# A change to a kernel

A Trainium2 kernel in Tile. Each change is traced through the code before it is run; then its result is given, and at the end why.

## The inputs

From the reference program:

~~~python
D_MODEL = 1024
BATCH = 1
SEQ = 256
DEPTH = 2
CHUNK = 64
N_MIXERS = 2
N_CONV_LAYERS = (DEPTH + 1) // 2
N_RET_LAYERS = DEPTH // 2
CONV_WIDTH = 31
RET_HEADS = 4
RET_QK_DIM = D_MODEL
RET_V_DIM = 2 * D_MODEL
RET_HEAD_QK = RET_QK_DIM // RET_HEADS
RET_HEAD_V = RET_V_DIM // RET_HEADS
ROPE_BASE = 10000.0
N_GROUPS = 4
EXPERTS_PER_GROUP = 8
N_EXPERTS = N_GROUPS * EXPERTS_PER_GROUP
TOP_K_IN_GROUP = 2
EXPERT_FF = D_MODEL // 2
DEEPNORM_ALPHA = (2.0 * DEPTH) ** 0.25
DEEPNORM_BETA = (8.0 * DEPTH) ** -0.25
LN_EPS = 1e-5
kernel_name = "hybrid_conv_retention_hmoe_deepnorm"
_drawn_inputs = setup_inputs
def setup_inputs(seed: int = 0) -> dict:
    key = jax.random.key(seed)
    ks = jax.random.split(key, 26)
    D, F = D_MODEL, EXPERT_FF
    nrm = jax.random.normal
    f32 = jnp.float32
    x = nrm(ks[0], (BATCH, SEQ, D), f32)
    offset = jax.random.randint(ks[1], (BATCH, 1), 0, 4096, dtype=jnp.int32)
    positions = (offset + jnp.arange(SEQ, dtype=jnp.int32)[None, :]).astype(jnp.int32)
    Lc, Lr = N_CONV_LAYERS, N_RET_LAYERS
    return {
        "x": x,
        "positions": positions,
        "conv_w_pw1": nrm(ks[2], (Lc, D, 2 * D), f32) * D ** -0.5,
        "conv_b_pw1": nrm(ks[3], (Lc, 2 * D), f32) * 0.02,
        "conv_w_dw": nrm(ks[4], (Lc, CONV_WIDTH, D), f32) * CONV_WIDTH ** -0.5,
        "conv_b_dw": nrm(ks[5], (Lc, D), f32) * 0.02,
        "conv_ln_g": 1.0 + 0.05 * nrm(ks[6], (Lc, D), f32),
        "conv_ln_b": nrm(ks[7], (Lc, D), f32) * 0.02,
        "conv_w_pw2": nrm(ks[8], (Lc, D, D), f32) * D ** -0.5 * DEEPNORM_BETA,
        "conv_b_pw2": nrm(ks[9], (Lc, D), f32) * 0.02,
        "ret_w_qkvg": nrm(ks[10], (Lr, D, 2 * RET_QK_DIM + 2 * RET_V_DIM), f32) * D ** -0.5,
        "ret_gn_g": 1.0 + 0.05 * nrm(ks[11], (Lr, RET_V_DIM), f32),
        "ret_gn_b": nrm(ks[12], (Lr, RET_V_DIM), f32) * 0.02,
        "ret_w_o": nrm(ks[13], (Lr, RET_V_DIM, D), f32) * RET_V_DIM ** -0.5 * DEEPNORM_BETA,
        "ln1_g": 1.0 + 0.05 * nrm(ks[14], (DEPTH, D), f32),
        "ln1_b": nrm(ks[15], (DEPTH, D), f32) * 0.02,
        "ln2_g": 1.0 + 0.05 * nrm(ks[16], (DEPTH, D), f32),
        "ln2_b": nrm(ks[17], (DEPTH, D), f32) * 0.02,
        "moe_w_grp": nrm(ks[18], (DEPTH, D, N_GROUPS), f32) * D ** -0.5,
        "moe_b_grp": nrm(ks[19], (DEPTH, N_GROUPS), f32) * 0.01,
        "moe_w_route": nrm(ks[20], (DEPTH, D, N_EXPERTS), f32) * D ** -0.5,
        "moe_b_route": nrm(ks[21], (DEPTH, N_EXPERTS), f32) * 0.01,
        "moe_w_gate": nrm(ks[22], (DEPTH, N_EXPERTS, D, F), f32) * D ** -0.5,
        "moe_w_up": nrm(ks[23], (DEPTH, N_EXPERTS, D, F), f32) * D ** -0.5,
        "moe_w_down": nrm(ks[24], (DEPTH, N_EXPERTS, F, D), f32) * F ** -0.5 * DEEPNORM_BETA,
    }
def setup_inputs(seed=0):
    import zlib
    import numpy as np
    out = dict(_drawn_inputs(seed))
    spreads = {}
    factors = {'conv_b_pw1': 5.773,
     'conv_b_dw': 4.317,
     'conv_ln_g': 3.234,
     'conv_ln_b': 6.319,
     'conv_b_pw2': 3.246,
     'ret_gn_g': 4.44,
     'ret_gn_b': 8.0,
     'moe_b_grp': 8.0,
     'moe_b_route': 6.7}
    for name, (base, spread) in spreads.items():
        noise = np.random.default_rng([zlib.crc32(name.encode()), seed]).standard_normal(out[name].shape)
        drawn = base * np.exp(spread * noise) if base else spread * noise
        out[name] = __import__('jax').numpy.asarray(drawn.astype(out[name].dtype))
    for name, factor in factors.items():
        out[name] = (out[name] * factor).astype(out[name].dtype)
    return out
~~~

## The kernel

This version passes the check below. Parts that the changes do not touch are left out, as marked.

~~~python
import math
from collections import deque
from contextlib import ExitStack
import concourse.bass as bass
import concourse.tile as tile
from concourse import mybir
from concourse.masks import make_identity
from concourse._compat import with_exitstack
F32 = mybir.dt.float32
F32R = mybir.dt.float32r
BF = mybir.dt.bfloat16
I32 = mybir.dt.int32
AF = mybir.ActivationFunctionType
OP = mybir.AluOpType
AX = mybir.AxisListType
P = 128
D = 1024
T = 256
KT = 8
DEPTH = 2
NE = 32
FF = 512
CAP = 64
CW = 31
NH = 4
VD = 2048
ALPHA = (2.0 * DEPTH) ** 0.25
EPS = 1e-5
RING = 12
OVER_AT = 22
T4 = 9
SPLIT = 4
PAIRED = 14
WARM = [11, 8, 8, 0, 2, 0, 2, 3]
YB = 2
TAPS_PE = [2, 2, 2, 2, 2, 2, 2, 14]
TAPS_POOL = [11, 12, 11, 8, 12, 11, 12, 7]
NCC = 262
GT = 5
DG = 2
RW = 2 * DEPTH * KT
GATED_AT = 12
DKN = 384
class Weights:
    def __init__(self, nc, ringp, splitp, pieces):
        self.nc, self.ringp, self.splitp, self.pieces = nc, ringp, splitp, pieces
        self.loaded = 0
        self.tiles, self.parts = {}, {}
        self.order = [2 * i + j for i, (_, sp) in enumerate(pieces) if sp for j in range(2)]
        self.nsplit = 0
        self.nused = 0
        self.at = 0
        self.between = []
        self.stop = len(pieces)
    def load(self, n=1):
        for _ in range(n):
            if self.loaded == len(self.pieces):
                return
            src = self.pieces[self.loaded][0]
            t = self.ringp.tile([P, 2048], F32, tag="ring", name=f"w{self.loaded}")
            if isinstance(src, list):
                v = t.rearrange("p (g a b) -> p g a b", g=2, b=P)
                for g in range(2):
                    self.nc.sync.dma_start(v[:, g], src[g])
                    if self.between:
                        self.between.pop(0)()
            else:
                v = t.rearrange("p (a b) -> p a b", a=src.shape[1])
                self.nc.sync.dma_start(v, src)
            self.tiles[self.loaded] = v
            self.loaded += 1
    def ahead(self, n, pool=False):
        while self.nsplit - self.nused < n and self.nsplit < len(self.order):
            u = self.order[self.nsplit]
            i, j = divmod(u, 2)
            if i >= min(self.loaded, self.stop):
                return
            w = self.tiles[i][:, 2 * j:2 * j + 2]
            hi = self.splitp.tile([P, 2, 512], F32R, tag="hi", name=f"h{u}")
            lo = self.splitp.tile([P, 2, 512], F32R, tag="lo", name=f"l{u}")
            self.nc.scalar.activation(hi, w, AF.Copy)
            (self.nc.gpsimd if pool else self.nc.vector).tensor_tensor(lo, w, hi.bitcast(F32), op=OP.subtract)
            self.parts[u] = (hi, lo)
            self.nsplit += 1
            if j:
                self.tiles.pop(i)
                self.load()
    def half(self):
        u = self.order[self.nused]
        self.nused += 1
        self.at = u // 2 + 1
        return self.parts.pop(u)
    def take(self):
        i = self.at
        self.at += 1
        return self.tiles.pop(i)
def col_pieces(w, cols, rows, split):
    v = w.rearrange("(k p) f -> p k f", p=P)
    return [(v[:, 4 * r:4 * r + 4, 512 * c:512 * c + 512], split) for c, r in zip(cols, rows)]
@with_exitstack
def trunk(ctx, tc, a, out):
    nc = tc.nc
    ET = mybir.EngineType
    V, S, G, PE = nc.vector, nc.scalar, nc.gpsimd, nc.tensor
    ctx.enter_context(tc.manual_schedule(engines={ET.PE, ET.Activation, ET.DVE, ET.Pool}))
    consts = ctx.enter_context(tc.tile_pool(name="consts", bufs=1))
    ringp = ctx.enter_context(tc.tile_pool(name="ring", bufs=RING))
    splitp = ctx.enter_context(tc.tile_pool(name="split", bufs=SPLIT))
    small = ctx.enter_context(tc.tile_pool(name="small", bufs=2))
    handp = ctx.enter_context(tc.tile_pool(name="hand", bufs=4))
    psum = ctx.enter_context(tc.tile_pool(name="psum", bufs=2, space=bass.MemoryType.PSUM))
    def acc1(name):
        return psum.tile([P, 512], F32, tag="acc", name=name, bufs=4)
    def hand(name, dt):
        return handp.tile([P, 4, T], dt, tag="hd", name=name)
    def sm1(name, dt=F32):
        return psum.tile([P, 512], dt, tag="sm", name=name, bufs=4)
    pieces = []
    pw1 = a["conv_w_pw1"][0].rearrange("(k p) f -> p k f", p=P)
    for c in range(KT):
        pieces.append(([pw1[:, :, g * D + c * P:g * D + c * P + P] for g in (1, 0)], False))
    pieces += col_pieces(a["conv_w_pw2"][0], [0, 1, 0, 1], [0, 0, 1, 1], True)
    plan = {}
    def planned(e, q, *steps):
        plan.setdefault((e, q), []).extend(steps)
    for p in range(NE // 2):
        e, both = 2 * p + 2, (2 * p, 2 * p + 1)
        planned(e - 1, 0, ("turn", e - 2))
        if p < PAIRED:
# ... lines 130 to 132 left out
            if p < PAIRED - 1:
                planned(e + 1, 0, ("down", both, 2))
                planned(e + 1, 1, ("down", both, 3), ("parts", p))
                planned(e + 2, 0, ("scatter", p))
            else:
                planned(e, 3, ("down", both, 2), ("down", both, 3))
                planned(e + 1, 0, ("parts", p))
                planned(e + 1, 2, ("scatter", p))
        else:
            if both[1] < NE - 1:
                planned(e, 0, ("turn", e - 1))
            for x in both:
                if x < NE - 2:
                    planned(x + 1, 1, ("down", (x,), 0))
                    planned(x + 1, 2, ("down", (x,), 1))
                    planned(x + 1, 3, ("down", (x,), 2))
                    planned(*((x + 2, 0) if x % 2 == 0 else (x + 1, 3)), ("down", (x,), 3))
    planned(NE - 2, 3, ("begin", 0))
    planned(NE - 1, 0, ("parts", NE // 2 - 2))
    planned(NE - 1, 2, *[("down", (NE - 2,), k) for k in (0, 1)])
    planned(NE - 1, 3, ("scatter", NE // 2 - 2), *[("down", (NE - 2,), k) for k in (2, 3)])
    planned(NE, 0, *[("down", (NE - 1,), k) for k in range(4)])
    def moe_pieces(L):
        wg = a["moe_w_gate"][L].rearrange("e (p k) f -> e p k f", k=KT)
        wu = a["moe_w_up"][L].rearrange("e (p k) f -> e p k f", k=KT)
        wd = a["moe_w_down"][L].rearrange("e (p k) f -> e p k f", k=4)
        o = []
        for e in range(NE + 1):
            for q in range(4):
                if e < NE:
                    o.append(((wg, wu)[q % 2][e, :, q // 2 * 4:q // 2 * 4 + 4, :], True))
                for step in plan.get((e, q), ()):
                    if step[0] == "down" and step[2] % 2 == 0:
                        o += [(wd[x, :, step[2]:step[2] + 2, :], False) for x in step[1]]
        return o
    pieces += moe_pieces(0)
    ends = [len(pieces)]
    pieces += col_pieces(a["ret_w_qkvg"][0], [c for c in range(12) for _ in range(2)], [0, 1] * 12, True)
    pieces += col_pieces(a["ret_w_o"][0], [0, 1] * 4, [0, 0, 1, 1, 2, 2, 3, 3], True)
    pieces += moe_pieces(1)
    ends.append(len(pieces))
    W = Weights(nc, ringp, splitp, pieces)
    cur = consts.tile([P, 2, D], F32, name="cur")
    cstk = ExitStack()
    cp = cstk.enter_context(tc.tile_pool(name="conv", bufs=1))
    pt = cp.tile([P, KT, 36], F32, name="pt")
    S.dma_start(pt, a["conv_par"])
    xT = cp.tile([P, KT, T], F32, tag="xTt", name="xT")
    def load_x(q):
        nc.sync.dma_start(xT[:, 4 * q:4 * q + 4], a["xT"][:, 4 * q:4 * q + 4])
    load_x(0)
    W.between.append(lambda: load_x(1))
    W.load(3)
    for tt in range(2):
        nc.sync.dma_start(cur[:, tt], a["x"][0, tt * P:(tt + 1) * P, :])
    cc = consts.tile([P, NCC], F32, name="cc")
    nc.sync.dma_start(cc, a["cc"])
    wrt = consts.tile([P, DEPTH, KT, 36], F32, name="wrt")
    nc.sync.dma_start(wrt, a["router_w"])
    lnr = consts.tile([RW, P], F32, name="lnr")
    nc.sync.dma_start(lnr, a["ln2_rows"])
    brt = consts.tile([1, DEPTH, 36], F32, name="brt")
# ... lines 195 to 197 left out
    slot = cc[:, 257:258]
# ... lines 199 to 201 left out
    onesb = consts.tile([P, P], BF, name="onesb")
    V.memset(onesb, 1.0)
    def warm(n, after=None):
        if not n:
            return
        ps = sm1("warm").rearrange("p (a b) -> p a b", a=4)
        if after is not None:
            PE.matmul(ps[:, 0, 0:1], onesf, after[:, 0:1], start=True, stop=True)
        for _ in range(n):
            PE.matmul(ps, onesb, onesb[:, None, :].to_broadcast([P, 4, P]), start=True, stop=True)
    warm(WARM[0])
    ident = consts.tile([P, P], F32, name="ident")
    make_identity(nc, ident)
    identb = consts.tile([P, P], BF, name="identb")
    G.tensor_copy(identb, ident)
    onesf = consts.tile([P, P], F32, name="onesf")
    G.memset(onesf, 1.0)
    epsc = consts.tile([P, 1], F32, name="epsc")
    G.memset(epsc, EPS)
    hpi = consts.tile([P, 1], F32, name="hpi")
    G.memset(hpi, math.pi / 2)
    triub = consts.tile([P, P], BF, name="triub")
    cosT = consts.tile([P, T], F32, name="cosT")
    sinT = consts.tile([P, T], F32, name="sinT")
    def cut(t):
        return [t[:, n:n + 512] for n in range(0, t.shape[1], 512)]
    def row_bcast(src, n):
        return bass.AP(tensor=src.tensor, offset=src.offset, ap=[[0, P], [1, n]])
    def spread_rows(L, o):
        for n in range(4):
            ps = sm1(f"row{L}{n}")
            for k in range(4):
                q = L * 2 * KT + n * 4 + k
                PE.matmul(ps[:, k * P:(k + 1) * P], ident[:RW, q:q + 1].to_broadcast([RW, P]), lnr, start=True, stop=True)
            S.activation(o[:, n * 512:(n + 1) * 512], ps, AF.Copy)
    def layer_stats(tt, halves, name):
        st = small.tile([P, 2, 6], F32, tag="bst", name=name + "st")
        for n in range(2):
            V.bn_stats(st[:, n], halves[n])
        mv = small.tile([P, 2], F32, tag="mv", name=name + "mv")
        V.bn_aggr(mv, st)
        std = small.tile([P, 1], F32, tag="std", name=name + "sd")
        S.activation(std, mv[:, 1:2], AF.Sqrt, bias=epsc)
        return mv, std
    def layer_norm(tt, halves, g, b, st):
        mv, std = st
        r = small.tile([P, 1], F32, tag="rst", name=f"r{tt}")
        for n in range(2):
            hs = slice(n * 512, (n + 1) * 512)
            V.scalar_tensor_tensor(cur[:, tt, hs], halves[n], mv[:, 0:1], g[n], op0=OP.subtract, op1=OP.mult)
            if n == 0:
                V.reciprocal(r, std)
        for n in range(2):
            hs = slice(n * 512, (n + 1) * 512)
            V.scalar_tensor_tensor(cur[:, tt, hs], cur[:, tt, hs], r, b[n], op0=OP.mult, op1=OP.add)
    def preload(f):
        t = small.tile([P, 1], F32, tag="pre", name="pre")
        S.activation(t, epsc, f)
    def transposes(tt, evac):
        v = cur[:, tt].rearrange("t (k p) -> t k p", p=P)
        for q in range(2):
            ps = sm1(f"tr{tt}{q}").rearrange("p (a b) -> p a b", a=4)
            for k in range(4):
                PE.transpose(ps[:, k], v[:, q * 4 + k], ident)
            evac(ps, tt, q)
# ... lines 267 to 276 left out
        def top(v, bits):
            m, ex = math.frexp(v)
            return math.ldexp(math.floor(m * 2.0 ** bits) / 2.0 ** bits, ex)
# ... lines 280 to 286 left out
        def rnd(o, i, m):
            G.tensor_scalar(o, i, m, None, op0=OP.add)
            G.tensor_scalar(o, o, m, None, op0=OP.subtract)
        def sub(part, c):
            G.tensor_scalar(tmp, part, c, None, op0=OP.mult)
            G.tensor_tensor(ang, ang, tmp, op=OP.subtract)
# ... lines 293 to 309 left out
        def finish():
            S.activation(sinT, ang, AF.Sin)
            S.activation(tmp, ang, AF.Abs)
            S.activation(cosT, tmp, AF.Sin, bias=hpi, scale=-1.0)
        return finish
    mark = {}
    def conv(front):
# ... lines 317 to 320 left out
        h = cp.tile([P, KT, T + CW - 1], F32, tag="h", name="h")
        G.memset(h[:, :, 0:CW - 1], 0.0)
        cv = cp.tile([P, KT, T], F32, name="cv")
        shift = cp.tile([P, T], F32, name="shift")
        dgs, sums, gps, ws, sqs, pws = {}, {}, {}, {}, {}, {}
        stat = sm1("stat")
        def taps(c):
            a, b = TAPS_PE[c], TAPS_PE[c] + TAPS_POOL[c]
            return range(a), range(a, b), range(b, CW)
        def tap(c, k):
            return h[:, c, k:k + T], pt[:, c, k:k + 1]
        def diags(c):
            n = TAPS_PE[c]
            dgs[c] = cp.tile([P, n, P], F32, tag=f"dg{n}", bufs=DG if n < 6 else 1, name=f"dg{c}")
            for k in range(n):
                if c < 4 or c == KT - 1:
                    V.tensor_scalar(dgs[c][:, k], ident, pt[:, c, k:k + 1], None, op0=OP.mult)
                else:
                    S.activation(dgs[c][:, k], ident, AF.Copy, scale=pt[:, c, k:k + 1])
        def pointwise(c):
            w = W.take()
            ps = sm1(f"pw1_{c}").rearrange("p (a b) -> p a b", a=2)
            for g in range(2):
                for kt in range(KT):
                    PE.matmul(ps[:, 1 - g], w[:, g, kt], xT[:, kt], start=kt == 0, stop=kt == KT - 1)
                    if g == 0 and kt == 5 and c:
                        pe_taps(c - 1)
            W.load()
            pws[c] = ps
        def sigmoid(c):
            sg = cp.tile([P, T], F32, tag="sg", name=f"sg{c}", bufs=2)
            S.activation(sg, pws[c][:, 1], AF.Sigmoid, bias=pt[:, c, 35:36])
            return sg
        def gated(c, sg):
            ps = pws.pop(c)
            V.scalar_tensor_tensor(h[:, c, CW - 1:], ps[:, 0], pt[:, c, 34:35], sg, op0=OP.add, op1=OP.mult)
        def pe_taps(c):
            sums[c] = (acc1(f"dwa{c}"), acc1(f"dwb{c}"))
            n = TAPS_PE[c]
            for k in range(n):
                PE.matmul(sums[c][0][:, :T], dgs[c][:, k], tap(c, k)[0], start=k == 0, stop=k == n - 1,
                          skip_group_check=True)
        def side_taps(c, lo, hi):
            for k in list(taps(c)[1])[lo:hi]:
                src, wk = tap(c, k)
                if c not in gps:
                    gps[c] = cp.tile([P, T], F32, tag="gp", name=f"gp{c}", bufs=2)
                    S.activation(gps[c], src, AF.Identity, bias=pt[:, c, 31:32], scale=wk)
                else:
                    t = cp.tile([P, T], F32, tag="gt", name=f"gt{c}_{k}", bufs=GT)
                    S.activation(t, src, AF.Copy, scale=wk)
                    G.tensor_tensor(gps[c], gps[c], t, op=OP.add)
        def main_taps(c, lo, hi):
            for i, k in list(enumerate(taps(c)[2]))[lo:hi]:
                src, wk = tap(c, k)
                o = sums[c][1 if i < 2 else 1 - i % 2][:, :T]
                if i:
                    V.scalar_tensor_tensor(o, src, wk, o, op0=OP.mult, op1=OP.add)
                elif c > 1:
                    V.scalar_tensor_tensor(o, src, wk, shift, op0=OP.mult, op1=OP.add)
                else:
                    V.tensor_scalar(o, src, wk, None, op0=OP.mult)
        def merge(c, part):
            V.tensor_tensor(cv[:, c], sums[c][1 - part][:, :T], cv[:, c] if part else gps[c], op=OP.add)
        def square(c):
            sqs[c] = cp.tile([P, T], F32, tag="sq", name=f"sq{c}", bufs=2)
            S.activation(sqs[c], cv[:, c], AF.Square)
        def stats(c):
            for tt in range(2):
                for i, src in enumerate((cv[:, c], sqs[c])):
                    at = tt * 2 + i
                    PE.matmul(stat[:, at:at + 1], src[:, tt * P:(tt + 1) * P], onesf[:, 0:1],
                              start=c == 0 and at == 0, stop=c == KT - 1, skip_group_check=True)
        def residual(tt):
            for n in range(2):
                PE.matmul(accs[tt][n], ident, cur[:, tt, n * 512:(n + 1) * 512], start=True, stop=False)
# ... lines 397 to 436 left out
        W.ahead(4, pool=True)
# ... lines 438 to 446 left out
        st = small.tile([P, 2, 2], F32, tag="cst", name="cst")
        V.tensor_scalar(st, stat[:, 0:4].rearrange("p (a b) -> p a b", a=2), 1.0 / D, None, op0=OP.mult)
        var = small.tile([P, 2, 2], F32, tag="cst", name="cvar")
# ... lines 450 to 456 left out
        dg = cp.tile([P, n, P], F32, tag=f"dg{n}", name="dgs")[:, 0:4].rearrange("p (i t) c -> p i t c", i=2)
        rows = sm1("rows").rearrange("p (i t) -> p i t", i=2)
        for i in (1, 0):
            for tt in range(2):
                V.tensor_scalar(dg[:, i, tt], ident, st[:, tt, i:i + 1], None, op0=OP.mult)
                PE.matmul(rows[:, i, tt * P:(tt + 1) * P], onesf, dg[:, i, tt], start=True, stop=True)
        mr = cp.tile([P, T], F32, tag="sg", name="mr", bufs=2)
        S.activation(mr, rows[:, 0], AF.Copy)
        residual(1)
        sh = cp.tile([P, KT, T], F32R, tag="xTt", name="sh")
        sl = cp.tile([P, KT, T + CW - 1], F32R, tag="h", name="sl")[:, :, 0:T]
        def split(c):
            S.activation(sh[:, c], cv[:, c], AF.Copy)
            V.tensor_tensor(sl[:, c], cv[:, c], sh[:, c].bitcast(F32), op=OP.subtract)
        def scaled(c):
            V.tensor_tensor(cv[:, c], cv[:, c], rows[:, 1], op=OP.mult)
            (V if c < 2 else G).tensor_tensor(cv[:, c], cv[:, c], mr, op=OP.add)
        for c in range(3):
            scaled(c)
# ... lines 476 to 479 left out
            if c:
                split(c - 1)
        split(KT - 1)
        project(lambda kt: sh[:, kt], lambda kt: sl[:, kt], 2, accs)
        norms(accs, cut(lg), cut(lb), "lnc", front)
        cstk.close()
    def norms(accs, lg, lb, name, front, ahead=2):
        preload(AF.Sqrt)
        st = [layer_stats(0, accs[0], f"{name}0")]
        warm(WARM[3], st[0][0])
        W.ahead(ahead, pool=True)
        layer_norm(0, accs[0], lg, lb, st[0])
        front(0)
        st.append(layer_stats(1, accs[1], f"{name}1"))
        warm(WARM[4], st[1][0])
        W.ahead(3, pool=True)
        layer_norm(1, accs[1], lg, lb, st[1])
        front(1)
        W.ahead(4)
    def halves(tt):
        return [cur[:, tt, n * 512:(n + 1) * 512] for n in range(2)]
    def project(sh, sl, nk, accs, before=None, fresh=None):
        def mm(w, kq, j, n, tts, ks):
            hi, lo = w
            for tt in tts:
                ts = slice(tt * P, (tt + 1) * P)
                o = accs[tt][n]
                for k in ks:
                    kt = kq * 4 + j * 2 + k
                    l = kt == nk * 4 - 1
                    PE.matmul(o, sh(kt)[:, ts], hi[:, k], start=tt == fresh and kt == 0, stop=False)
                    PE.matmul(o, sh(kt)[:, ts], lo[:, k], start=False, stop=False)
                    PE.matmul(o, sl(kt)[:, ts], hi[:, k], start=False, stop=l)
        both = range(2)
        for kq in range(nk):
            if before:
                before(kq)
            if kq == 0:
                w = [[W.half() for j in both] for n in both]
                for n in both:
                    mm(w[n][0], kq, 0, n, both, [0])
                mm(w[0][0], kq, 0, 0, both, [1])
                W.ahead(1)
                mm(w[0][1], kq, 1, 0, both, both)
                W.ahead(2)
                mm(w[1][0], kq, 0, 1, both, [1])
                W.ahead(3)
                mm(w[1][1], kq, 1, 1, both, both)
                W.ahead(4)
            elif kq < nk - 1:
                for n in both:
                    for j in both:
                        mm(W.half(), kq, j, n, both, both)
                        W.ahead(4)
            else:
                w = [[W.half() for j in both] for n in both]
                for tt in both:
                    for n in both:
                        for j in both:
                            mm(w[n][j], kq, j, n, [tt], both)
    def ret_front():
        x = [[hand(f"x{p}{q}", F32R) for q in range(2)] for p in "hl"]
        ps0 = {}
        def low(ps, tt, q):
            ts = slice(tt * P, (tt + 1) * P)
            V.tensor_tensor(x[1][q][:, :, ts], ps, x[0][q][:, :, ts].bitcast(F32), op=OP.subtract)
        def evac(ps, tt, q):
            S.activation(x[0][q][:, :, tt * P:(tt + 1) * P], ps, AF.Copy)
            if tt == 0:
                ps0[q] = ps
            else:
                low(ps0[q], 0, q)
                low(ps, tt, q)
        def front(tt):
            transposes(tt, evac)
        mark["x"] = x
        return front
    def retention(front):
        x = mark["x"]
        def xh(kt):
            return x[0][kt // 4][:, kt % 4]
        def xl(kt):
            return x[1][kt // 4][:, kt % 4]
        with tc.tile_pool(name="ret", bufs=1) as rp:
            for tt in range(2):
                G.tensor_scalar(cur[:, tt], cur[:, tt], ALPHA, None, op0=OP.mult)
            def t4(name, dt=F32):
                return rp.tile([P, 2, 512], dt, tag="t4", bufs=T4, name=name)
            qk = [t4(f"qk{h}").rearrange("p a (b t) -> p (a b) t", t=T) for h in range(NH)]
            dms, gns, vv, gg, yh, yl = {}, {}, {}, {}, {}, {}
            def load_head(h):
                dms[h] = rp.tile([P, DKN], F32, tag="dm", name=f"dm{h}")
                nc.sync.dma_start(dms[h], a["decay"][h])
            def load_gn(h):
                gns[h] = rp.tile([P, 2, 512], F32, tag="gn", name=f"gn{h}")
                hs = slice(h * 512, (h + 1) * 512)
                nc.sync.dma_start(gns[h][:, 0], row_bcast(a["ret_gn_g"][0, hs], 512))
                nc.sync.dma_start(gns[h][:, 1], row_bcast(a["ret_gn_b"][0, hs], 512))
            def qk_chunk(c):
                ps = [acc1(f"qk{c}{i}").rearrange("p (b t) -> p b t", b=2) for i in range(2)]
                for j in range(4):
                    hi, lo = W.half()
                    for k in range(2):
                        kt = j * 2 + k
                        for ct in range(4):
                            cs = slice(ct * P, (ct + 1) * P)
                            o = ps[ct // 2][:, ct % 2]
                            PE.matmul(o, hi[:, k, cs], xh(kt), start=kt == 0 and ct % 2 == 0, stop=False,
                                      skip_group_check=True)
                            PE.matmul(o, hi[:, k, cs], xl(kt), start=False, stop=False, skip_group_check=True)
                            PE.matmul(o, lo[:, k, cs], xh(kt), start=False, stop=kt == KT - 1, skip_group_check=True)
                    W.ahead(4)
                for i in range(2):
                    v, o = ps[i], qk[(c % 2) * 2 + i][:, c // 2 * 2:c // 2 * 2 + 2]
                    t1 = rp.tile([P, 2, T], F32, tag="on", bufs=2, name=f"ro{c}{i}")
                    V.tensor_tensor(o, v, cosT[:, None, :].to_broadcast([P, 2, T]), op=OP.mult)
                    V.tensor_tensor(t1, v, sinT[:, None, :].to_broadcast([P, 2, T]), op=OP.mult)
                    G.tensor_tensor(o[:, 0], o[:, 0], t1[:, 1], op=OP.subtract)
                    G.tensor_tensor(o[:, 1], o[:, 1], t1[:, 0], op=OP.add)
            def vg_half(ps, half):
                for j in range(2):
                    hi, lo = W.half()
                    for k in range(2):
                        kt = half * 4 + j * 2 + k
                        for tt in range(2):
                            ts = slice(tt * P, (tt + 1) * P)
                            PE.matmul(ps[tt], xh(kt)[:, ts], hi[:, k], start=kt == 0, stop=False)
                            PE.matmul(ps[tt], xh(kt)[:, ts], lo[:, k], start=False, stop=False)
                            PE.matmul(ps[tt], xl(kt)[:, ts], hi[:, k], start=False, stop=kt == KT - 1)
                    W.ahead(4)
            def scores(h):
                p = rp.tile([P, DKN], F32, tag="pT", name=f"pT{h}")
                ps = sm1(f"sc{h}")
                for jt in range(2):
                    js = slice(jt * P, (jt + 1) * P)
                    o = ps[:, 0:T] if jt == 0 else ps[:, T:T + P]
                    for d2 in range(2):
                        PE.matmul(o, qk[h][:, 2 + d2, js], qk[h][:, d2, jt * P:T], start=d2 == 0, stop=d2 == 1)
                V.tensor_tensor(p, ps[:, :DKN], dms[h], op=OP.mult)
                if h + 1 < NH:
                    load_head(h + 1)
                return p
            def attend(h, p):
                gg[h] = t4(f"gg{h}")
                for it in range(2):
                    po = sm1(f"o{h}{it}")
                    PE.matmul(po, p[:, it * P:(it + 1) * P], vv[h][:, 0], start=True, stop=it == 0)
                    if it:
                        PE.matmul(po, p[:, T:T + P], vv[h][:, 1], start=False, stop=True)
                    st = small.tile([P, 6], F32, tag="ost", name=f"ost{h}{it}")
                    V.bn_stats(st, po)
                    mv = small.tile([P, 2], F32, tag="mv", name=f"omv{h}{it}")
                    V.bn_aggr(mv, st)
                    std = small.tile([P, 1], F32, tag="std", name=f"osd{h}{it}")
# ... lines 634 to 636 left out
                    r = small.tile([P, 1], F32, tag="rst", name=f"or{h}{it}")
# ... lines 638 to 641 left out
            def gate(h, ps):
                for tt in range(2):
                    sg = rp.tile([P, 512], F32, tag="on", bufs=2, name=f"sg{h}{tt}")
                    S.activation(sg, ps[tt], AF.Silu)
                    V.tensor_tensor(gg[h][:, tt], gg[h][:, tt], sg, op=OP.mult)
            def y_tiles(h):
                yh[h], yl[h] = [t4(f"y{p}{h}", F32R).rearrange("p a (b t) -> p (a b) t", t=T) for p in "hl"]
                for tt in range(2):
                    ps = sm1(f"yt{h}{tt}").rearrange("p (a b) -> p a b", a=4)
                    for k in range(4):
                        PE.transpose(ps[:, k], gg[h][:, tt, k * P:(k + 1) * P], ident)
                    ts = slice(tt * P, (tt + 1) * P)
                    S.activation(yh[h][:, :, ts], ps, AF.Copy)
                    V.tensor_tensor(yl[h][:, :, ts], ps, yh[h][:, :, ts].bitcast(F32), op=OP.subtract)
            load_head(0)
            load_gn(0)
            for c in range(4):
                qk_chunk(c)
            p = {}
            for c in range(4, 12):
                ps = [acc1(f"vg{c}{tt}") for tt in range(2)]
                vg_half(ps, 0)
                if 0 <= c - 6 < NH:
                    attend(c - 6, p.pop(c - 6))
                if 0 <= c - 5 < NH:
                    p[c - 5] = scores(c - 5)
                if c >= 10:
                    y_tiles(c - 10)
                vg_half(ps, 1)
                if c < 8:
                    vv[c - 4] = t4(f"vv{c - 4}")
                    for tt in range(2):
                        S.activation(vv[c - 4][:, tt], ps[tt], AF.Copy)
                else:
                    gate(c - 8, ps)
            lg, lb = [hand(f"ln1{n}", F32).rearrange("p a t -> p (a t)") for n in "gb"]
            nc.sync.dma_start(lg, row_bcast(a["ln1_g"][1], D))
            nc.sync.dma_start(lb, row_bcast(a["ln1_b"][1], D))
            accs = [[acc1(f"wo_{tt}{n}") for n in range(2)] for tt in range(2)]
            for n in range(2):
                PE.matmul(accs[1][n], ident, cur[:, 1, n * 512:(n + 1) * 512], start=True, stop=False)
            def before(kq):
                if kq in (1, 2):
                    y_tiles(kq + 1)
            project(lambda kt: yh[kt // 4][:, kt % 4], lambda kt: yl[kt // 4][:, kt % 4], NH, accs, before, fresh=0)
            rows = halves(0)
            for n in range(2):
                V.tensor_tensor(rows[n], accs[0][n], rows[n], op=OP.add)
            norms([rows, accs[1]], cut(lg), cut(lb), "lnr", front)
    def moe_front(L):
        xT = []
        def evac(ps, tt, q):
            o = xT[q][:, :, tt * P:(tt + 1) * P]
            if tt and q:
                V.tensor_copy(o, ps)
            else:
                S.activation(o, ps, AF.Copy)
        def front(tt):
            if tt == 0:
                xT.extend(hand(f"xr{L}{q}", F32) for q in range(2))
                mark["lg"] = sm1("lg")[:, 0:72].rearrange("p (a b) -> p a b", a=2)
            lgp = mark["lg"]
            PE.matmul(lgp[:, tt], onesf[0:1, :], brt[0:1, L], start=True, stop=False, skip_group_check=True)
            transposes(tt, evac)
            ts = slice(tt * P, (tt + 1) * P)
            for kt in range(KT):
                PE.matmul(lgp[:, tt], xT[kt // 4][:, kt % 4, ts], wrt[:, L, kt], start=False, stop=kt == KT - 1,
                          skip_group_check=True)
        return front
    def moe(L, next_front):
        lgp = mark["lg"]
        with tc.tile_pool(name=f"moe{L}", bufs=1) as mp:
            x1h = mp.tile([P, 2, KT, P], F32R, name="x1h")
            x1l = mp.tile([P, 2, KT, P], F32R, name="x1l")
            comb = mp.tile([P, 2, NE], F32, name="comb")
            posm = mp.tile([P, 2, NE], F32, name="posm")
            posT = mp.tile([NE, T], BF, name="posT")
            flag = mp.tile([1, 1], I32, name="flag")
            with tc.tile_pool(name=f"exp{L}", bufs=1) as ep:
                for tt in range(2):
                    v = cur[:, tt].rearrange("t (p k) -> t p k", k=KT)
                    hv = x1h[:, tt].rearrange("t k p -> t p k")
                    lv = x1l[:, tt].rearrange("t k p -> t p k")
                    S.activation(hv, v, AF.Copy)
                    G.tensor_tensor(lv, v, hv.bitcast(F32), op=OP.subtract)
                route(L, ep, lgp, comb, posm, posT, flag)
                fin = experts(L, ep, x1h, x1l, comb, posm, posT, flag)
                norms([fin[0], fin[1]], *mark["ln2"], f"lnm{L}", next_front(), 4)
    def route(L, ep, lg, comb, posm, posT, flag):
        space = ep.tile([P, 1024], F32, tag="gl", name=f"route{L}")
        used = [0]
        def words(n):
            used[0] += n
            return space[:, used[0] - n:used[0]]
        def t2(n):
            t = words(2 * n)
            return t.rearrange("p (a b) -> p a b", a=2) if n > 1 else t
        def t2b():
            return words(NE).bitcast(BF).rearrange("p (a b) -> p a b", a=2)
        def bc(x, n):
            return x[:, :, None].to_broadcast([P, 2, n])
        def first_max(x, n, is_first=OP.is_equal):
            m = t2(1)
            V.tensor_reduce(m, x, op=OP.max, axis=AX.X)
            warm(WARM[6], m)
            eq = t2(n)
            V.tensor_tensor(eq, x, bc(m, n), op=OP.is_equal)
            V.scalar_tensor_tensor(eq, eq, -64.0, iota[:, None, :n].to_broadcast([P, 2, n]), op0=OP.mult, op1=OP.add)
            f = t2(1)
            V.tensor_reduce(f, eq, op=OP.min, axis=AX.X)
            warm(WARM[7], f)
            V.tensor_tensor(eq, eq, bc(f, n), op=is_first)
            return m, eq
# ... lines 755 to 769 left out
        pp = sm1("pos")[:, 0:64].rearrange("p (a b) -> p a b", a=2)
        PE.matmul(pp[:, 0], triub, mb[:, 0], start=True, stop=True)
        PE.matmul(pp[:, 1], onesb, mb[:, 0], start=True, stop=False)
        PE.matmul(pp[:, 1], triub, mb[:, 1], start=False, stop=True)
        V.tensor_tensor(m2, m2, m1, op=OP.subtract)
        ex = t2(1)
        S.activation(ex, m2, AF.Exp)
        V.scalar_tensor_tensor(posm, pp, 1.0, mask, op0=OP.add, op1=OP.mult)
        def rest():
            pg = t2(1)
# ... lines 780 to 785 left out
            V.tensor_tensor(oh2, oh2, bc(ex, 32), op=OP.mult)
            V.tensor_tensor(comb, oh1, oh2, op=OP.add)
            posb = t2b()
            V.tensor_copy(posb, posm)
            over = t2b()
            V.tensor_scalar(over, posm, CAP + 1.0, None, op0=OP.is_ge)
            def turned():
                pt = sm1("posT", BF)
                for tt in range(2):
                    PE.transpose(pt[:NE, tt * P:(tt + 1) * P], posb[:, tt], identb)
                fp = sm1("flag")
                PE.matmul(fp[:1, 0:64], onesb[:, 0:1], over.rearrange("p a b -> p (a b)"), start=True, stop=True)
                V.tensor_copy(posT, pt[:NE, :T])
                ff = words(1)[:1]
                V.tensor_reduce(ff, fp[:1, 0:64], op=OP.add, axis=AX.X)
                V.tensor_copy(flag, ff)
            return turned
        mark["rest"] = rest
    def experts(L, ep, x1h, x1l, comb, posm, posT, flag):
        xg, gsl, gls, hs, s0, ys, ohs, gus, wds = {}, {}, {}, {}, {}, {}, {}, {}, {}
        def one_hots(pr):
            o = ep.tile([P, 2, 2, CAP], F32R, tag="oh", name=f"oh{pr}", bufs=2)
            V.tensor_tensor(o, iota1[:, None, None, :CAP].to_broadcast([P, 2, 2, CAP]),
                            posm[:, :, 2 * pr:2 * pr + 2, None].to_broadcast([P, 2, 2, CAP]), op=OP.is_equal)
            ohs[pr] = o
        def gather(pr, qs=range(4)):
            o = ohs[pr]
            if 0 in qs:
                xg[pr] = ep.tile([P, KT, 2, 2 * CAP], F32R, tag="xg", name=f"xg{pr}", bufs=2)
            x = xg[pr]
            for q in qs:
                ps = sm1(f"gp{pr}{q}").rearrange("p (k e h c) -> p k e h c", k=2, e=2, h=2)
                for k in range(2):
                    for h, src in enumerate((x1h, x1l)):
                        for tt in range(2):
                            PE.matmul(ps[:, k, :, h], src[:, tt, q * 2 + k], o[:, tt], start=tt == 0, stop=tt == 1)
                S.activation(x[:, q * 2:q * 2 + 2], ps.rearrange("p k e h c -> p k e (h c)"), AF.Copy)
        def gate_up(e, i):
            j, m = divmod(i, 2)
            if i == 0:
                gus[e] = [acc1(f"gu{e}{m}") for m in range(2)]
            for b in range(2):
                hi, lo = W.half()
                for k in range(2):
                    kt = j * 4 + b * 2 + k
                    l = xg[e // 2][:, kt, e % 2]
                    PE.matmul(gus[e][m], l, hi[:, k], start=kt == 0, stop=False)
                    PE.matmul(gus[e][m], l, lo[:, k], start=False, stop=kt == KT - 1)
                if i < 3 or b == 0:
                    W.ahead(4)
        def hidden(e, m):
            if m == 0:
                gls[e] = ep.tile([CAP, 2, 512], F32, tag="gl", name=f"gl{e}")
            gl = gls[e]
            S.activation(gl[:, m], gus[e][m][CAP:P], AF.Copy)
            V.tensor_tensor(gl[:, m], gus[e][m][0:CAP], gl[:, m], op=OP.add)
            if m == 0:
                return
            gus.pop(e)
            S.activation(gl[:, 0], gl[:, 0], AF.Silu)
            hs[e] = ep.tile([CAP, 4, P], F32, tag="h", name=f"h{e}")
            V.tensor_tensor(hs[e].rearrange("s k p -> s p k"), gl[:, 0].rearrange("s (p k) -> s p k", k=4),
                            gl[:, 1].rearrange("s (p k) -> s p k", k=4), op=OP.mult)
            W.ahead(4)
        def turn(e):
            h = hs[e]
            ps = sm1(f"hT{e}")
            p = ps[:, 0:256].rearrange("p (k c) -> p k c", k=4)
            for k in range(4):
                PE.transpose(p[:, k], h[:, k], ident[:CAP, :CAP])
            if e % 2 == 0:
                pr, gp = e // 2, ps[:, 256:258]
                for tt in range(2):
                    PE.matmul(gp, ohs[pr][:, tt].rearrange("p j c -> p (j c)").bitcast(F32), comb[:, tt, e:e + 2],
                              start=tt == 0, stop=tt == 1)
            hs[e] = ep.tile([P, 4, CAP], F32, tag="h32", name=f"h32{e}", bufs=3)
            S.activation(hs[e], p, AF.Copy)
            if e % 2 == 0:
                gsl[pr] = ep.tile([P, 1], F32, tag="gsl", name=f"gsl{pr}", bufs=2)
                for j in range(2):
                    js = slice(j * CAP, (j + 1) * CAP)
                    V.tensor_copy(gsl[pr][js], gp[js, j:j + 1])
# ... lines 868 to 881 left out
        def places(pr):
            sp = sm1(f"sp{pr}")
            for j in range(2):
                e = 2 * pr + j
                PE.matmul(sp[j * CAP:(j + 1) * CAP, :T], identb[:NE, e:e + 1].to_broadcast([NE, CAP]), posT,
                          start=True, stop=True)
            s0[pr] = ep.tile([P, T], F32R, tag="s0", name=f"s0{pr}", bufs=2)
            V.tensor_scalar(s0[pr], sp[:, :T], slot, None, op0=OP.is_equal)
        def parts(pr):
            g = gsl[pr]
            yh, yl = [hand(f"y{p}{pr}", F32R).rearrange("p a t -> p (a t)").rearrange("p (n c) -> p n c", n=2) for p in "hl"]
            for n in range(2):
                S.activation(yh[:, n], ys[pr][n], AF.Copy, scale=g)
                V.scalar_tensor_tensor(yl[:, n], ys[pr][n], g, yh[:, n].bitcast(F32), op0=OP.mult, op1=OP.subtract)
            ys[pr] = (yh, yl)
        def scatter(pr, on=None):
            for tt in range(2):
                for n in range(2):
                    held = on and tt in on
                    ps = on[tt][n] if held else sm1(f"sc{pr}{tt}{n}")
                    for i in range(2):
                        PE.matmul(ps, s0[pr][:, tt * P:(tt + 1) * P], ys[pr][i][:, n], start=not held and i == 0,
                                  stop=i == 1 and (pr == NE // 2 - 1 or not held))
                    if not held:
                        o = halves(tt)[n]
                        V.tensor_tensor(o, ps, o, op=OP.add)
        def begin(tt):
            fin[tt] = [sm1(f"fin{tt}{n}") for n in range(2)]
            for n in range(2):
                PE.matmul(fin[tt][n], ident, halves(tt)[n], start=True, stop=False)
        def run(e, q):
            for what, *step in plan.get((e, q), ()):
                if what == "down":
                    down(*step)
                elif what == "turn":
                    turn(*step)
                elif what == "begin":
                    begin(*step)
                elif what == "parts":
                    places(*step)
                    parts(*step)
                else:
                    scatter(*step, fin)
        fin = {}
        W.stop = ends[L]
        one_hots(0)
        warm(WARM[5])
        gather(0, range(2))
        turned = mark["rest"]()
        one_hots(1)
        for e in range(NE):
            p = e // 2
            if e == OVER_AT:
                rv = nc.values_load(flag[0:1, 0:1], min_val=0, max_val=T * NE)
                big = ep.tile([P, 2048], F32, tag="xg", name="ovx", bufs=2)
                mid = [ep.tile([P, 1024], F32, tag="gl", name="ovgl")[:CAP], hand("ovy", F32).rearrange("p a t -> p (a t)")[:CAP]]
                row = ep.tile([P, T], F32, tag="s0", name="ovs", bufs=2)
                pair = [acc1(f"ov{n}") for n in range(2)]
                with tc.If(rv > 0):
                    overflow(L, x1h, x1l, comb, posm, big, mid, row, pair)
            for q in range(4):
                gate_up(e, q)
                if e == 0 and q == 0:
                    turned()
                    for tt in range(2):
                        G.tensor_scalar(cur[:, tt], cur[:, tt], ALPHA, None, op0=OP.mult)
                if q == 0 and e % 2 == 0 and 0 < e < NE - 2:
                    one_hots(p + 1)
                if e == 0 and q == 1:
                    gather(0, range(2, 4))
                if q > 1:
                    hidden(e, q - 2)
                run(e, q)
                if e == NE - 2 and q == 0:
                    rows = ep.tile([P, 2048], F32, tag="xg", name=f"rows{L}", bufs=2)
                    spread_rows(L, rows)
            if e % 2 == 0 and e + 2 < NE:
                gather(p + 1)
            if L == 0 and e == 0:
                mark["rot"] = rotary_tables()
            if L == 0 and e == 4:
                mark["rot"]()
        p = NE // 2 - 1
        places(p)
        turn(NE - 1)
        run(NE, 0)
        begin(1)
        parts(p)
        scatter(p, fin)
        rows = cut(rows)
        mark["ln2"] = rows[0:2], rows[2:4]
        W.stop = len(pieces)
        return fin
    def overflow(L, x1h, x1l, comb, posm, big, mid, row, pair):
        wg = a["moe_w_gate"][L].rearrange("e (p k) f -> e p k f", k=KT)
        wu = a["moe_w_up"][L].rearrange("e (p k) f -> e p k f", k=KT)
        wd = a["moe_w_down"][L].rearrange("e (p k) f -> e p k f", k=4)
        x32 = [x1h.bitcast(F32), x1l.bitcast(F32)]
        with tc.For_i(0, NE) as e:
            es = bass.ds(e, 1)
            pe, ce = big[:, 1920:1922], big[:, 1922:1924]
            nc.vector.tensor_copy(pe, posm[:, :, es].rearrange("p a b -> p (a b)"))
            nc.vector.tensor_copy(ce, comb[:, :, es].rearrange("p a b -> p (a b)"))
            for r in range(1, T // CAP):
                o = big[:, 1536:1664].rearrange("p (a c) -> p a c", a=2)
                nc.vector.tensor_tensor(o, iota1[:, None, r * CAP:(r + 1) * CAP].to_broadcast([P, 2, CAP]),
                                        pe[:, :, None].to_broadcast([P, 2, CAP]), op=OP.is_equal)
                xg = big[:, 0:512].rearrange("p (k c) -> p k c", k=KT)
                ps = sm1(f"og{r}").rearrange("p (k c) -> p k c", k=KT)
                for kt in range(KT):
                    for i in range(4):
                        nc.tensor.matmul(ps[:, kt], x32[i // 2][:, i % 2, kt], o[:, i % 2], start=i == 0, stop=i == 3)
                nc.vector.tensor_copy(xg, ps)
                gp = sm1(f"ogs{r}")
                for tt in range(2):
# ... lines 997 to 1004 left out
                gu = pair
                for m, wsrc in enumerate((wg, wu)):
                    for kt in range(KT):
                        w = big[:, 512 + kt % 2 * 512:1024 + kt % 2 * 512]
                        nc.sync.dma_start(w, wsrc[es, :, kt, :].rearrange("o p f -> (o p) f"))
                        nc.tensor.matmul(gu[m][:CAP], xg[:, kt], w, start=kt == 0, stop=kt == KT - 1)
                sg = mid[0][:, 0:512]
                nc.scalar.activation(sg, gu[0][:CAP], AF.Silu)
# ... lines 1013 to 1036 left out
    def out_front():
        def front(tt):
            for n in range(2):
                nc.sync.dma_start(out[0, tt * P:(tt + 1) * P, n * 512:(n + 1) * 512], halves(tt)[n])
        return front
# ... lines 1042 to 1053 left out
    dm = np.zeros((NH, P, DKN), np.float32)
# ... lines 1055 to 1075 left out
_INS = ["x", "positions", "conv_w_pw1", "conv_w_pw2", "conv_b_pw2", "ret_w_qkvg", "ret_gn_g", "ret_gn_b", "ret_w_o",
        "ln1_g", "ln1_b", "moe_w_gate", "moe_w_up", "moe_w_down"]
def kernel(**inputs):
# ... lines 1079 to 1083 left out
    for n, v in _layout(inputs).items():
# ... lines 1085 to 1087 left out
        aps[n] = nc.dram_tensor(f"in_{n}_dram", v.shape, mybir.dt.from_np(v.dtype), kind="ExternalInput").ap()
    out = nc.dram_tensor("out_0_dram", (1, T, D), F32, kind="ExternalOutput").ap()
# ... lines 1090 to 1094 left out
~~~

## The check

Each version is built for the chip and then run in the instruction-level simulator with its race detector on. The run must end, and the outputs must be finite and agree with the reference within bounds. A version can fail by a data race, a semaphore race, a deadlock, NaN or inf, wrong values, a read of memory that it has not written, or a refusal by the build. The simulator fills memory that was never written with NaN and refuses most reads of bytes that still belong to an earlier tile. Tile gives a tile its slot at its first write; tiles of one tag take their slots in the order in which the code first writes them, while other ready work may be reordered; a deadlock over slots is found when the kernel is built.

## Change 1, to the kernel above

~~~diff
--- before.py
+++ after.py
@@ -31,6 +31,7 @@
 T4 = 9
 SPLIT = 4
 PAIRED = 14
+ROWS_AT = (29, 0)
 WARM = [11, 8, 8, 0, 2, 0, 2, 3]
 YB = 2
 TAPS_PE = [2, 2, 2, 2, 2, 2, 2, 14]
@@ -41,6 +42,7 @@
 RW = 2 * DEPTH * KT
 GATED_AT = 12
 DKN = 384
+RET_ORDER = [4, 0, 1, 2, 3, 5, 6, 7, 8, 9, 10, 11]
 class Weights:
     def __init__(self, nc, ringp, splitp, pieces):
         self.nc, self.ringp, self.splitp, self.pieces = nc, ringp, splitp, pieces
@@ -167,7 +169,7 @@
         return o
     pieces += moe_pieces(0)
     ends = [len(pieces)]
-    pieces += col_pieces(a["ret_w_qkvg"][0], [c for c in range(12) for _ in range(2)], [0, 1] * 12, True)
+    pieces += col_pieces(a["ret_w_qkvg"][0], [c for c in RET_ORDER for _ in range(2)], [0, 1] * 12, True)
     pieces += col_pieces(a["ret_w_o"][0], [0, 1] * 4, [0, 0, 1, 1, 2, 2, 3, 3], True)
     pieces += moe_pieces(1)
     ends.append(len(pieces))
@@ -550,8 +552,23 @@
             else:
                 low(ps0[q], 0, q)
                 low(ps, tt, q)
+        def first(tt, parts):
+            ts = slice(tt * P, (tt + 1) * P)
+            for i, (w, lo) in enumerate(parts):
+                for kt in range(KT):
+                    xs = x[w][kt // 4][:, kt % 4, ts]
+                    ws = mark["w0"][kt // 2][lo][:, kt % 2]
+                    PE.matmul(mark["v0"][tt], xs, ws, start=i == 0 and kt == 0 and w == 0 and lo == 0,
+                              stop=w == 1 and kt == KT - 1)
         def front(tt):
             transposes(tt, evac)
+            if tt == 0:
+                mark["v0"] = [acc1(f"v0{n}") for n in range(2)]
+                mark["w0"] = [W.half() for _ in range(4)]
+                first(0, [(0, 0), (0, 1)])
+            else:
+                first(0, [(1, 0)])
+                first(1, [(0, 0), (0, 1), (1, 0)])
         mark["x"] = x
         return front
     def retention(front):
@@ -655,10 +672,13 @@
                     V.tensor_tensor(yl[h][:, :, ts], ps, yh[h][:, :, ts].bitcast(F32), op=OP.subtract)
             load_head(0)
             load_gn(0)
+            vv[0] = t4("vv0")
+            for tt in range(2):
+                S.activation(vv[0][:, tt], mark["v0"][tt], AF.Copy)
             for c in range(4):
                 qk_chunk(c)
             p = {}
-            for c in range(4, 12):
+            for c in range(5, 12):
                 ps = [acc1(f"vg{c}{tt}") for tt in range(2)]
                 vg_half(ps, 0)
                 if 0 <= c - 6 < NH:
@@ -952,8 +972,8 @@
                 if q > 1:
                     hidden(e, q - 2)
                 run(e, q)
-                if e == NE - 2 and q == 0:
-                    rows = ep.tile([P, 2048], F32, tag="xg", name=f"rows{L}", bufs=2)
+                if (e, q) == ROWS_AT:
+                    rows = x1h.bitcast(F32).rearrange("p a k t -> p (a k t)")
                     spread_rows(L, rows)
             if e % 2 == 0 and e + 2 < NE:
                 gather(p + 1)
@@ -964,13 +984,13 @@
         p = NE // 2 - 1
         places(p)
         turn(NE - 1)
+        W.stop = len(pieces)
         run(NE, 0)
         begin(1)
         parts(p)
         scatter(p, fin)
         rows = cut(rows)
         mark["ln2"] = rows[0:2], rows[2:4]
-        W.stop = len(pieces)
         return fin
     def overflow(L, x1h, x1l, comb, posm, big, mid, row, pair):
         wg = a["moe_w_gate"][L].rearrange("e (p k) f -> e p k f", k=KT)
~~~

### Trace

1. The diff, hunk by hunk.
   - `ROWS_AT = (29, 0)` and `RET_ORDER` are new constants. `RET_ORDER` puts column chunk 4 first.
   - The `ret_w_qkvg` pieces follow `RET_ORDER`, two row pieces per chunk, in tag "ring".
   - `ret_front` gains `first`, two PSUM tiles `v00` and `v01` of tag "acc" (4 slots), and four `W.half()` results kept in `mark["w0"]` (tags "hi" and "lo", `SPLIT` = 4 slots each).
   - `retention` copies `mark["v0"]` into `vv[0]` (tag "t4") before the qk chunks, and the v/g loop becomes `range(5, 12)`.
   - `rows` moves from a fresh "xg" tile to the bytes of `x1h`, at (29, 0).
   - `W.stop = len(pieces)` moves up, to before `run(NE, 0)`.

2. Do the weights arrive in the order of use? The new piece order is 4, 4, 0, 0, 1, 1, 2, 2, 3, 3, 5, 5 and so on. The consumers are `front(0)` with four halves (chunk 4), `qk_chunk(0..3)` with four each, then c = 5..11 with two `vg_half` calls of two halves each. Both give 12 chunks of four halves. In `first`, `mark["w0"][kt // 2][lo][:, kt % 2]` maps kt 0..7 to halves 0..3: row piece 0 holds kt 0..3 and row piece 1 holds kt 4..7. The order matches.

3. Is the sum right? `first(0, [(0, 0), (0, 1)])` does high×hi and high×lo, and `start` is true only at i = 0, kt = 0. The later `first(0, [(1, 0)])` has w = 1, so it never starts. Its last matmul, at kt = 7, stops. For tt = 1 all three products come in one call. These are the same three products as `vg_half`, into a full bank of 512 fp32 each. The values are sound.

4. Is `rows` in `x1h` safe? `x1h` is [P, 2, 8, 128], so 2048 words, and `spread_rows` writes 4 × 512. Readers of `x1h` are `gather` and `overflow`. `gather(p + 1)` runs at even e with e + 2 < 32, so the last is at e = 28 for pair 15, issued before (29, 0). `overflow` is at e = 22. The pool `mp` outlives `norms`, which reads the rows. Tracked dependencies order the ACT writes after the PE reads. This place closes.

5. Is the v/g loop still complete? At c = 5, `scores(0)` runs; at c = 6, `attend(0)` reads `vv[0]`, written before the qk chunks; c = 5..7 write `vv[1..3]`; c = 8..11 gate. The number of "t4" tiles is unchanged, only `vv0` is first written before `qk0`. It stays live until `attend(0)`, where it was read before too, and the simultaneous count by then is the same. Some of `attend` is left out, but its read `vv[h][:, 0]` is printed.

6. Do the PSUM slots suffice? `v00` and `v01` take two "acc" slots after `gus` and `ys` of the last pairs have been read by `hidden` and `parts`. Two remain and both return after the `vv[0]` copies. `x` low tiles read in `first(0, [(1, 0)])` are written by `low(ps0[q], 0, q)` during `transposes(1, evac)`, issued before it. This closes.

7. Now the "hi" and "lo" slots during `norms` for layer 0's MoE, called with `ahead` = 4. At the time of `W.ahead(ahead, pool=True)`, `stop` is `len(pieces)`, and `while self.nsplit - self.nused < n` brings the lead to 4. Call the halves h0..h3 from the first ret piece. All four slots of each tag are occupied.
   - `front(0)` runs four `W.half()`: `nused` rises by 4, the lead is 0. `first(0, ...)` reads h0..h3 for tt = 0.
   - `norms` then does `layer_stats(1, ...)`, `warm`, and `W.ahead(3, pool=True)`. Before the change the lead was still 4 here, so this call did nothing. Now the lead is 0 < 3, so it issues splits h4, h5, h6.
   - `front(1)` comes afterwards, and its `first(1, [(0, 0), (0, 1), (1, 0)])` reads every hi and lo of `mark["w0"]` again.

8. Can the call in step 7 return early? The guard is `if i >= min(self.loaded, self.stop)`. The ring has 12 tiles, and each finished split calls `self.load()`, so the piece after the two chunk-4 pieces should be loaded. `stop` is past it. The bodies of `down` and the first loads are partly left out, but the ring running nearly dry would contradict its role. The splits are issued.

9. Who frees the slot that h4 needs? With four slots all held by h0..h3, `S.activation(hi, w, AF.Copy)` for h4 must wait for the last reader of one of them. Every one of the four has its last readers in `first(0, [(1, 0)])` and `first(1, ...)` inside `front(1)`; lo halves are read there too.
   - `first(1, ...)` on PE reads `x[0][q][:, :, 128:256]`, written by `S.activation(x[0][q]..., ps, AF.Copy)` in `evac` for tt = 1.
   - That activation is issued on ScalarE after the h4 split. `manual_schedule` names `ET.Activation`, so code order is ScalarE's order, and the Trainium skill describes the ScalarE queue as strict FIFO.
   - Cycle: h4's activation waits for `first(1)`; `first(1)` waits for the tt = 1 evacuation; the evacuation waits behind h4's activation.

10. Is a slot waiting on a later instruction always fatal? A test case is `warm(WARM[4], ...)` with two matmuls: it needs an "sm" slot while `fin[1]` holds two and `tr00`, `tr01` hold two until `low(ps0[q], 0, q)` in `front(1)`. That `low` is on VectorE behind `layer_norm(1)`, and neither depends on the warm matmuls on PE, so the wait resolves. A forward wait alone is therefore harmless. The one in step 9 differs because the release needs ScalarE work queued behind the waiter. It does not resolve.

11. Could the other half of `front(1)` free a slot earlier? h0 is read by `first(0, [(1, 0)])` and also by `first(1)`; all eight kt values appear in each, so no half is spared. Even `first(0, [(1, 0)])` is behind the tt = 1 transposes on PE, yet those are not the obstacle; the evacuation on ScalarE is.

12. Weighing. Steps 2 to 6 closed. The riskiest place is the `W.ahead(3, pool=True)` between `front(0)` and `front(1)`, with `SPLIT` = 4 left unchanged. The cycle of step 9 arises whatever the timing, and a cycle over slots is found at build. The remaining doubt is whether ScalarE order could be rearranged around the blocked split. The forecast is a deadlock.

Verdict before the run: it deadlocks (chance of passing: 8 in 100).

### Result

The version deadlocked.

~~~text
DeadlockException: Deadlock detected!
Tile h412_6260 (needed by I-6262, InstActivation from kernel.py::83) is waiting for a slot of tag 'hi' of pool 'split' (bufs=4); all of that tag's slots are held by h408_6193, h409_6197, h410_6203, h411_6207.
Tile w218_6268 (needed by I-6269, InstDMACopy from kernel.py::71) is waiting for a slot of tag 'ring' of pool 'ring' (bufs=12); all of that tag's slots are held by w206_5985, w207_5992, w208_6015, w209_6021, w210_6045, w211_6086, w212_6105, w213_6136, w214_6154, w215_6160, w216_6201, w217_6211.
Tile dm1_6908 (needed by I-6909, InstDMACopy from kernel.py::589) is waiting for a slot of tag 'dm' of pool 'ret' (bufs=1); all of that tag's slots are held by dm0_6345.
Tile gn1_7009 (needed by I-7010, InstDMACopy from kernel.py::593) is waiting for a slot of tag 'gn' of pool 'ret' (bufs=1); all of that tag's slots are held by gn0_6347.
If the tiles on a line above must be live at the same time, raise bufs= for their tag or give some of them another tag.
  line 1110, in kernel: with tile.TileContext(nc) as tc:
~~~

## Trying a fix

Step 9 names this fault: h412 (I-6262, tag 'hi') waits for a slot while h408 to h411, the four halves in mark["w0"], hold all bufs=4. The middle W.ahead(3, pool=True) must not split while front(1) is unissued; the w218, dm1 and gn1 lines follow from the stall.

~~~diff
--- before.py
+++ after.py
@@ -495,5 +495,6 @@
         st.append(layer_stats(1, accs[1], f"{name}1"))
         warm(WARM[4], st[1][0])
-        W.ahead(3, pool=True)
+        if ahead < 3:
+            W.ahead(3, pool=True)
         layer_norm(1, accs[1], lg, lb, st[1])
         front(1)
~~~

The norms of moe passes 4, so its middle call goes; there it added nothing before the change. conv and retention keep the default 2 and their middle split. W.ahead(4) after front(1) then waits only for matmuls whose evacuations and low parts are already queued, and fills the four halves that qk_chunk(0) takes. The remaining risk is a fault hidden behind the deadlock, such as in the moved rows or vv0; the slot counts recounted there close. Chance of passing: 87 in 100.

The patched version was refused by the build.

~~~text
DOES NOT COMPILE: [INTERNAL_ERROR] [NCC_INLA001] Unhandled exception with message: === BIR verification failed ===
Reason: Instruction output is consumed by FP32r matmult I-1278 but is not rounded to FP32r
Instruction: I-5811
Opcode: Activation
Instruction Source: (Activation: I-5811)Source Kernel "kernel:"File "kernel.py",line 238
Output index: 0
Argument AP:
Access Pattern: [[2048,128],[1,512]]
Offset: 0
Memory Location: {x1h_1205}@SB<0,180736>(128x8192)#Internal DebugInfo: <x1h_1205||[128, 2, 8, 128]>
[cut]
~~~

### A second try, on top of the first

The slot deadlock of the first try is gone; the fault it hid now shows. The build refuses I-5811, an Activation writing [[2048,128],[1,512]] at offset 0 of x1h_1205: the first 512-word row of spread_rows, whose output is F32 through rows = x1h.bitcast(F32). I-1278 is an FP32r matmult on that location, likely the first gather. The verifier does not spare a write issued after the readers. The change's rows line set it off; step 4 weighed only lifetime. The rows need their own F32 tile. Writing them as F32R would round the gains and biases, and an 'xg' tile at (29, 0) would wait for xg14, which gate_up(29, 3) still reads. A second tile of tag "x1h" in mp, bufs=1, keeps place and space.

~~~diff
--- before.py
+++ after.py
@@ -733,5 +733,6 @@
         lgp = mark["lg"]
         with tc.tile_pool(name=f"moe{L}", bufs=1) as mp:
-            x1h = mp.tile([P, 2, KT, P], F32R, name="x1h")
+            mark["mp"] = mp
+            x1h = mp.tile([P, 2, KT, P], F32R, tag="x1h", name="x1h")
             x1l = mp.tile([P, 2, KT, P], F32R, name="x1l")
             comb = mp.tile([P, 2, NE], F32, name="comb")
@@ -975,5 +976,5 @@
                 run(e, q)
                 if (e, q) == ROWS_AT:
-                    rows = x1h.bitcast(F32).rearrange("p a k t -> p (a k t)")
+                    rows = mark["mp"].tile([P, 2048], F32, tag="x1h", name=f"rows{L}")
                     spread_rows(L, rows)
             if e % 2 == 0 and e + 2 < NE:
~~~

The rows become a separate F32 location, as the original 'xg' rows were beside F32R gathers, and both tiles take 8192 bytes per partition. Their first write waits for x1h's last readers: overflow at 22 and the last gather at 28, both issued earlier, so no slot cycle arises. Pool mp outlives norms. Remaining risks are a use of x1h on a left-out line after (29, 0) and another fault the refusal hid. Chance of passing: 87 in 100.

The patched version passed the check.

The run confirms the pair of cures: the refusal came only once the slots resolved, and the separate `rows` tile ends that refusal. The tile's hunks were not run without the first patch; the patched version was not run on a chip. Both faults are cured. Nothing usable is given up: with `SPLIT` = 4 all four slots stay held until `front(1)`, so the middle call in layer 0's MoE `norms` could not split there, and before the change it issued nothing. The slot sharing keeps `rows` at (29, 0).

## Why change 1 failed

First rule, from the code and the deadlock: a split that finds every slot of its tag held may not be issued ahead of work on its own queue on which each release of a slot depends. In the first kernel no front called `W.half()`, so in layer 0's MoE `norms` the lead was still 4 and the middle call issued nothing.

Second rule, from the refusal: an Activation that writes a memory location that an FP32r matmul reads must round to FP32r, even for bytes used afterwards for something else. Before the change the rows had an F32 tile of tag "xg", a location of their own that no FP32r matmul read. Sharing a slot with an F32R tile is allowed; an Activation writing unrounded F32 into the tile itself is not.

On a chip. The build stops while the instructions are being ordered, so no program exists and nothing reaches a chip.

The trace in hindsight. The forecast was right, and by the real cause. Steps 7 and 9 decided it. Step 4 did not hold: "This place closes" weighed size, lifetime and dependencies (not lifetime alone, as the second try has it) but left out the dtype, and the build refused F32 writes into `x1h`. The deadlock hid this, so step 12's "Steps 2 to 6 closed" falls with it. Step 4 also names only `gather` and `overflow` as readers of `x1h`; `G.tensor_tensor(lv, v, hv.bitcast(F32), op=OP.subtract)` reads it too, though before the experts.

Another slip: step 10 has "`warm(WARM[4], ...)` with two matmuls"; `after` is given, so it issues one `onesf` matmul plus two, three in all. Also, "neither depends on the warm matmuls" does not hold for `low(ps0[1], 0, 1)`: on VectorE it stands behind the `low` that reads `tr10`, whose transposes follow the warm matmuls on PE. The wait still resolves, because `layer_norm(1, ...)` reads `fin[1]` for the last time without them and so frees its two slots.

Step 8 leaned on partly left-out lines ("the ring running nearly dry would contradict its role"); the message settles it: h412 is itself waiting, so the split was issued, and w206 to w217 hold all twelve ring slots. Step 5 leaned on the partly left-out `attend`, and step 6 on the left-out `down` for the slots of `ys`; the patched version, which passed, bears both out. Step 12's doubt, whether ScalarE order could move around the blocked split, is settled: it did not.

To carry over. When consumption of prefetched tiles moves earlier under `manual_schedule`, recompute the lead at every later prefetch call, and check whether the work that frees the slot, or anything that this work waits for, sits behind that prefetch on the same engine's queue. When a tile's bytes are reused, check the dtype that its readers demand as well as its lifetime.
